# A change to a kernel

A Trainium2 kernel in raw Bass. Each change is traced through the code before it is run; then its result is given, and at the end why.

## The inputs

From the reference program:

~~~python
D_MODEL = 1024
BATCH = 1
SEQ = 512
DEPTH = 2
DEC_BATCH = 8
DEC_SEQ = 8
PAST_LEN = 4096
PAGE_SIZE = 128
HEAD_DIM = 64
RET_WIDTH = D_MODEL // 4
NSA_WIDTH = D_MODEL // 2
GDN_WIDTH = D_MODEL - RET_WIDTH - NSA_WIDTH
MIX_WIDTH = RET_WIDTH + NSA_WIDTH + GDN_WIDTH
RET_HEADS = RET_WIDTH // HEAD_DIM
NSA_HEADS = NSA_WIDTH // HEAD_DIM
NSA_KV_HEADS = 2
NSA_GROUP = NSA_HEADS // NSA_KV_HEADS
GDN_HEADS = GDN_WIDTH // HEAD_DIM
CMP_BLOCK = 32
CMP_STRIDE = 16
SEL_BLOCK = 64
N_SELECT = 16
WINDOW = 512
RET_CHUNK = 64
GDN_CHUNK = 64
CONV_WIDTH = 4
SEL_QBLK = 32
WIN_QBLK = 128
ROPE_THETA = 10000.0
EPS = 1e-6
N_CACHE_SLOTS = 4
PROJ_WIDTH = sum(w for _, w in PROJ_SPLITS)
kernel_name = 'hymba_retention_nsa_gdn_step'
_drawn_inputs = setup_inputs
def setup_inputs(seed: int = 0) -> dict:
    key = jax.random.key(seed)
    ks = jax.random.split(key, 24)
    n_pages = PAST_LEN // PAGE_SIZE
    n_used = DEC_BATCH * n_pages
    n_phys = (5 * n_used + 3) // 4
    win_buf = min(WINDOW, PAST_LEN)
    nrm = lambda k, shape, s: jax.random.normal(k, shape, jnp.float32) * s
    dt = jnp.exp(jax.random.uniform(ks[16], (DEPTH, GDN_HEADS), jnp.float32, math.log(1e-3), math.log(1e-1)))
    return {
        'x_prompt': nrm(ks[0], (BATCH, SEQ, D_MODEL), 1.0),
        'x_sample': nrm(ks[1], (DEC_BATCH, DEC_SEQ, D_MODEL), 1.0),
        'cache_nsa_kv': nrm(ks[2], (DEPTH, n_phys, PAGE_SIZE, N_CACHE_SLOTS, NSA_KV_HEADS, HEAD_DIM), 1.0),
        'page_table': jax.random.permutation(ks[3], n_phys)[:n_used].reshape(DEC_BATCH, n_pages).astype(jnp.int32),
        'state_nsa_win': nrm(ks[4], (DEPTH, DEC_BATCH, win_buf, 2, NSA_KV_HEADS, HEAD_DIM), 1.0),
        'state_ret': nrm(ks[5], (DEPTH, DEC_BATCH, RET_HEADS, HEAD_DIM, HEAD_DIM), 0.5),
        'state_gdn': nrm(ks[6], (DEPTH, DEC_BATCH, GDN_HEADS, HEAD_DIM, HEAD_DIM), 0.1),
        'state_gdn_conv': nrm(ks[7], (DEPTH, DEC_BATCH, CONV_WIDTH - 1, 3 * GDN_WIDTH), 1.0),
        'w_in': nrm(ks[8], (DEPTH, D_MODEL, PROJ_WIDTH), D_MODEL ** -0.5),
        'w_out': nrm(ks[9], (DEPTH, MIX_WIDTH, D_MODEL), MIX_WIDTH ** -0.5),
        'norm_pre': 1.0 + nrm(ks[10], (DEPTH, D_MODEL), 0.02),
        'norm_post': 1.0 + nrm(ks[11], (DEPTH, D_MODEL), 0.02),
        'ret_gn': 1.0 + nrm(ks[12], (DEPTH, RET_WIDTH), 0.02),
        'gdn_norm': 1.0 + nrm(ks[13], (DEPTH, HEAD_DIM), 0.02),
        'gdn_conv': nrm(ks[14], (DEPTH, CONV_WIDTH, 3 * GDN_WIDTH), CONV_WIDTH ** -0.5),
        'gdn_a_log': jnp.log(jax.random.uniform(ks[15], (DEPTH, GDN_HEADS), jnp.float32, 1.0, 16.0)),
        'gdn_dt_bias': dt + jnp.log(-jnp.expm1(-dt)),
        'cmp_w1': nrm(ks[17], (DEPTH, 2, CMP_BLOCK, HEAD_DIM, HEAD_DIM), (CMP_BLOCK * HEAD_DIM) ** -0.5),
        'cmp_b1': nrm(ks[18], (DEPTH, 2, HEAD_DIM), 0.02),
        'cmp_w2': nrm(ks[19], (DEPTH, 2, HEAD_DIM, HEAD_DIM), HEAD_DIM ** -0.5),
    }
def setup_inputs(seed=0):
    import zlib
    import numpy as np
    out = dict(_drawn_inputs(seed))
    spreads = {}
    factors = {'ret_gn': 12.797, 'gdn_norm': 13.052, 'cmp_b1': 37.23, 'cache_nsa_kv': 5.13}
    for name, (base, spread) in spreads.items():
        noise = np.random.default_rng([zlib.crc32(name.encode()), seed]).standard_normal(out[name].shape)
        drawn = base * np.exp(spread * noise) if base else spread * noise
        out[name] = __import__('jax').numpy.asarray(drawn.astype(out[name].dtype))
    for name, factor in factors.items():
        out[name] = (out[name] * factor).astype(out[name].dtype)
    return out
~~~

## The kernel

This version passes the check below. Parts that the changes do not touch are left out, as marked.

~~~python
import concourse.bass as bass
from concourse import mybir
from contextlib import ExitStack, contextmanager
import numpy as np
F32 = mybir.dt.float32
BF16 = mybir.dt.bfloat16
I32 = mybir.dt.int32
ALU = mybir.AluOpType
ACT = mybir.ActivationFunctionType
AX = mybir.AxisListType
D = 1024
SEQ = 512
DEPTH = 2
NB, NT = 8, 8
# ... lines 15 to 17 left out
NH, G, R = 8, 2, 4
WIN = 512
P = 128
KD = D // P
NTILE = 5
ROWS = [P, P, P, P, NB * NT]
# ... lines 24 to 40 left out
COLS = NH * NT
NKEYG = 2 * GT + 1
def constants():
# ... lines 44 to 50 left out
    pos = np.zeros((P, NTILE), np.float32)
# ... lines 52 to 106 left out
    be = np.zeros((P, GT, P))
# ... lines 108 to 122 left out
class Steps:
    def __init__(self, sem, names):
        self.sem, self.names, self.at = sem, list(names), {n: i + 1 for i, n in enumerate(names)}
        assert len(self.at) == len(self.names)
        self.next = 0
    def done(self, eng, name, ins):
        assert self.next < len(self.names) and self.names[self.next] == name, (name, self.names[self.next:self.next + 2])
        self.next += 1
        return ins.then_inc(self.sem, 1)
    def link(self, eng, name, ins):
        self.done(eng, name, ins)
        eng.wait_ge(self.sem, self.next)
    def wait(self, eng, name):
        eng.wait_ge(self.sem, self.at[name])
def b_(ap, axis, shape):
    return ap.unsqueeze(axis).broadcast_to(shape)
def build(nc, A, O):
    es = ExitStack()
    used = []
    def sb(scope, name, shape, dt=F32):
        used.append(name)
        name = name if used.count(name) == 1 else f"{name}_{used.count(name)}"
        return scope.enter_context(nc.sbuf_tensor(name, shape, dt))
    @contextmanager
    def stage(sems):
        with ExitStack() as st:
            got = [st.enter_context(nc.semaphore(n)) for n in sems]
            with nc.Block() as block:
                yield block, got
            for s in got:
                nc.gpsimd.sem_clear(s)
            nc.all_engine_barrier()
# ... lines 155 to 158 left out
    with es:
        X = sb(es, "X", [P, NTILE, D])
        MIX = sb(es, "MIX", [P, NTILE, D])
# ... lines 162 to 184 left out
        def bk(i, a=None):
            ap = bank[i][:, :]
            return ap if a is None else ap.rearrange("p (a b) -> p a b", a=a)
        with stage(["loaded", "filled"]) as (block, (loaded, filled)):
# ... lines 189 to 201 left out
        with nc.Fori(0, DEPTH) as l:
            v = dict(X=X, MIX=MIX, US=US, QRS=QRS, ones=ones, eps=eps, cf=cf, cb=cb, ident=ident, bk=bk, nc=nc, W1=W1, W2=W2, B1=B1,
                     early_columns=en, REGS=REGS)
            layer(nc, A, O, l, sb, stage, v)
        with stage(["written"]) as (block, (written,)):
# ... lines 207 to 211 left out
def layer(nc, A, O, l, sb, stage, v):
    with ExitStack() as scope:
# ... lines 214 to 216 left out
        with ExitStack() as s2:
            Y = [u[:, GQKV:GQKV + CW] for u in U]
            g_log = sb(s2, "g_log", [P, NTILE, H4])
            with ExitStack() as s3:
                project(nc, A, O, l, s3, sb, stage, v, U, Y, g_log)
            with ExitStack() as s3:
                retention(nc, A, O, l, s3, sb, stage, v, U)
            with ExitStack() as s3:
                delta(nc, A, O, l, s3, sb, stage, v, U, Y, g_log)
        with ExitStack() as s2:
            prompt_attention(nc, A, O, l, s2, sb, stage, v, U)
    with ExitStack() as scope:
        sample_attention(nc, A, O, l, scope, sb, stage, v)
    with ExitStack() as scope:
        out_project(nc, A, l, scope, sb, stage, v)
def project(nc, A, O, l, scope, sb, stage, v, U, Y, g_log):
    X, ident, bk, MIX = v['X'], v['ident'], v['bk'], v['MIX']
# ... lines 234 to 236 left out
    NC, RING = len(chunks), 4
    hT = sb(scope, "hT", [P, KD, 4 * P + 64])
    W = sb(scope, "W", [P, RING, 2, 512])
    ss = sb(scope, "ss", [P, NTILE])
# ... lines 241 to 245 left out
    sp_ = sb(scope, "sp_", [P, 3, NTILE, H4])
    nrm = sb(scope, "nrm", [P, NTILE, 8])
# ... lines 248 to 252 left out
    XP, XC = A['conv_p'], A['conv_s']
    every = range(NTILE)
    conv = lambda t: [f"{x}{t}" for x in ("c0", "c1", "c1a", "c2", "c2a", "c3", "c3a")]
    rope_n = lambda r, t: [f"{r}{x}{t}" for x in "ab12"]
    with stage(["gain", "act_s", "dve_s", "pe_s", "w_used", "proj_done", "e_act", "e_dve", "par", "raw", "shift", "rot", "outs"] +
               [f"w{i}" for i in range(RING)]) as \
            (block, (gain, act_s, dve_s, pe_s, w_used, proj_done, e_act, e_dve, par, raw, shift, rot, outs, *wsem)):
        act = Steps(act_s, [f"{n}{t}" for t in every for n in ("sq", "rt")] + ["al"] + [f"gg{t}" for t in every] + [f"bt{t}" for t in every] +
                    ["ab", "ex", "ln"] + [f"ys{t}" for t in every] + [f"gt{t}" for t in every] + [f"ng{t}" for t in every] + ["sq"] +
                    [f"rg{t}" for t in every])
        dve = Steps(dve_s, ["zero", "z1", "z2"] + [f"{n}{t}" for t in every for n in ("rs", "xn", "h0", "h1")] + ["al"] + [f"a1{t}" for t in every] +
                    ["mx"] + conv(0) + ["sg", "gl"] + sum([conv(t) for t in range(1, 5)], []) + sum([rope_n("kv", t) for t in every], []) +
                    [f"{n}{t}" for t in every for n in ("s2", "ss")] + ["rc", "q8"] + [f"nm{t}" for t in every] +
                    sum([rope_n("nq", t) + [f"nqc{t}"] for t in every], []) + sum([rope_n("rq", t) for t in every], []))
        pe = Steps(pe_s, [f"T{t}" for t in every])
        wv = A['w_in'][l].rearrange("(k p) c -> p k c", p=P)
        def have(e, c, t):
            u = c * NTILE + t
            e.wait_ge(e_dve if u % 2 else e_act, u // 2 + 1)
        def copies(e, c, engine):
            for t in every:
                u = c * NTILE + t
                if u % 2 == engine:
# ... lines 276 to 279 left out
                    else:
                        half = (b - a) // 2
                        o, i = U[t][:, a:a + half], bk(u % 8)[0:64, 0:half]
                        nc.vector.tensor_copy(o, i) if engine else nc.scalar.activation(o, i, ACT.Copy)
# ... lines 284 to 286 left out
                    else:
                        nc.scalar.activation(o, i, ACT.Copy).then_inc(e_act, 1)
        @block.sync
        def _(e):
            def weights(c, j):
                a, b = chunks[c]
                if c == 1 or c and j == RING - 1:
                    e.wait_ge(proj_done, c * NTILE)
                elif c:
                    e.wait_ge(w_used, (c - 2) * (RING - 1) + j + 1)
                e.dma_start(W[:, j, :, 0:b - a], wv[:, 2 * j:2 * j + 2, a:b]).then_inc(wsem[j], 16)
            def shifted(t):
                if t:
                    dve.wait(e, f"c3a{t-1}")
                for k in range(1, 4):
                    src = XP[3 - k + t * P:3 - k + (t + 1) * P, :] if t < 4 else XC[:, 3 - k:3 - k + NT, :]
                    e.dma_start(XS[0:ROWS[t], k - 1, :], src).then_inc(shift, 16)
# ... lines 304 to 313 left out
            e.dma_start(gpre[:, :], A['norm_pre'][l].rearrange("(k p) -> p k", p=P), allow_slow_non_contiguous=True).then_inc(gain, 16)
# ... lines 315 to 356 left out
            e.wait_ge(outs, 16 * (3 + 2 * NTILE))
            e.wait_ge(rot, 64)
        @block.scalar
        def _(e):
            for t in every:
                n = ROWS[t]
                x = xn[0:n, t % 2, :]
                if t >= 2:
                    pe.wait(e, f"T{t-2}")
                act.link(e, f"sq{t}", nc.scalar.activation(x, X[0:n, t, :], ACT.Square, accum_out=ss[0:n, t:t + 1]))
                act.link(e, f"rt{t}", nc.scalar.activation(ss[0:n, t:t + 1], ss[0:n, t:t + 1], ACT.Sqrt, scale=1.0 / D, bias=v['eps'][0:n, :]))
# ... lines 368 to 394 left out
            act.done(e, "sq", nc.scalar.activation(nrm[:, :, :], nrm[:, :, :], ACT.Sqrt, bias=v['eps'][:, :]))
# ... lines 396 to 399 left out
        def _(e):
# ... lines 401 to 403 left out
            e.wait_ge(gain, 16)
            for t in every:
                n = ROWS[t]
                act.wait(e, f"rt{t}")
                dve.link(e, f"rs{t}", nc.vector.reciprocal(ss[0:n, t:t + 1], ss[0:n, t:t + 1]))
                dve.done(e, f"xn{t}", nc.vector.tensor_scalar(xn[0:n, t % 2, :], X[0:n, t, :], ss[0:n, t:t + 1], None, ALU.mult))
                pe.wait(e, f"T{t}")
# ... lines 411 to 415 left out
            def rope(nm, t, src, dst, s, w):
                n, m = ROWS[t], w // 32
# ... lines 418 to 420 left out
                sv = src.rearrange("p s (m c) -> p s m c", c=32)
# ... lines 422 to 426 left out
            def convolve(t):
                n, y = ROWS[t], Y[t]
                e.wait_ge(shift, 48 * (t + 1))
                dve.link(e, f"c0{t}", nc.vector.tensor_tensor(y, y, cw[0:n, 3, :], ALU.mult))
# ... lines 431 to 435 left out
            for t in every:
                n = ROWS[t]
# ... lines 438 to 444 left out
            dve.done(e, "gl", nc.vector.tensor_tensor(g_log[:, :, :], sp_[:, 2, :, :], b_(alog[:, :], 1, [P, NTILE, H4]), ALU.mult))
# ... lines 446 to 458 left out
            for t in every:
                n = ROWS[t]
# ... lines 461 to 463 left out
                dve.link(e, f"ss{t}", nc.vector.tensor_reduce(nrm[0:n, t, :], tq, AX.X, ALU.add))
            act.wait(e, "sq")
            dve.link(e, "rc", nc.vector.reciprocal(nrm[:, :, :], nrm[:, :, :]))
            dve.link(e, "q8", nc.vector.tensor_scalar(nrm[:, :, 0:4], nrm[:, :, 0:4], SCALE, None, ALU.mult))
            for t in every:
                n, qk = ROWS[t], heads(Y[t][:, 0:512])
                dve.done(e, f"nm{t}", nc.vector.tensor_tensor(qk, qk, b_(nrm[0:n, t, :], 2, [n, 8, HD]), ALU.mult))
            copies(e, 6, 1)
            for t in every:
                n = ROWS[t]
# ... lines 474 to 487 left out
        def _(e):
            def transpose_rows(t):
                n = ROWS[t]
# ... lines 491 to 495 left out
                pe.done(e, f"T{t}", mm)
            def product(c, t, k):
                a, b = chunks[c]
                if t < 4:
                    return nc.tensor.matmul(bk((c * NTILE + t) % 8)[:, 0:b - a], hT[:, k, t * P:(t + 1) * P],
                                            W[:, k // 2, k % 2, 0:b - a], start=(k == 0), stop=(k == KD - 1))
                half = (b - a) // 2
                for side in range(2):
                    mm = nc.tensor.matmul(bk((c * NTILE + t) % 8)[side * 64:(side + 1) * 64, 0:half], hT[:, k, 4 * P:4 * P + 64],
                                          W[:, k // 2, k % 2, side * half:(side + 1) * half], start=(k == 0), stop=(k == KD - 1))
                return mm
            transpose_rows(0)
            for t in every:
                if t + 1 < NTILE:
# ... lines 510 to 517 left out
            for c in range(1, NC):
                for j in range(RING):
                    e.wait_ge(wsem[j], 16 * (c + 1))
                    for t in every:
                        u = c * NTILE + t
# ... lines 523 to 530 left out
def load_states(e, S, src, loaded, l):
    for h in range(H4):
        hp, o = h // 2, (h % 2) * HD
        e.dma_start(S[o:o + HD, :, hp, o:o + HD], src[l].rearrange("b h d e -> h d b e")[h]).then_inc(loaded, 16)
def retention(nc, A, O, l, scope, sb, stage, v, U):
    TILES = (0, 1, 4, 2, 3)
    ORDER = [("front", 0), ("front", 1)]
    for i in range(NTILE):
        ORDER += [("back", i)] + ([("front", i + 2)] if i + 2 < NTILE else []) + [("norm", i)]
# ... lines 540 to 551 left out
    bk, cf, ident, MIX = v['bk'], v['cf'], v['ident'], v['MIX']
    dn = ["z1", "z2"]
    pn = []
    for what, i, t in ORDER:
        if what == "front":
            dn += [f"{x}{t}" for x in ("qk", "att0", "att1", "kd")]
            dn += ["qm0", "qm1", "vm"] if t == 4 else []
            pn += [f"T{t}", f"a{t}"]
# ... lines 560 to 563 left out
        if what == "norm":
            dn += [f"{x}{t}" for x in ("m", "m2", "ce", "sq", "va", "rc", "n1", "n2", "n3")]
            dn += [f"ss{k}{j}" for k in range(4) for j in "ms"] if t == 4 else []
    with stage(["dve_s", "act_s", "pe_s", "loaded", "gl", "outs"]) as (block, (dve_s, act_s, pe_s, loaded, gl, outs)):
        dve = Steps(dve_s, dn)
        act = Steps(act_s, [f"sq{t}" for t in TILES])
        pe = Steps(pe_s, pn)
# ... lines 571 to 585 left out
        def _(e):
            for t in TILES:
                dve.wait(e, f"va{t}")
                act.done(e, f"sq{t}", nc.scalar.activation(st[0:ROWS[t], 2, :], st[0:ROWS[t], 2, :], ACT.Sqrt,
                                                           scale=1.0 / HD, bias=v['eps'][0:ROWS[t], :]))
        @block.tensor
        def _(e):
            for what, i, t in ORDER:
                u, n = U[t], ROWS[t]
                QK, ATT, KDc = QK_[:, i % 2], ATT_[:, i % 2], KDc_[:, i % 2]
                if what == "front":
# ... lines 597 to 600 left out
                    pe.done(e, f"T{t}", mm)
# ... lines 602 to 641 left out
        def _(e):
# ... lines 643 to 647 left out
            for what, i, t in ORDER:
                u, n, k = U[t], ROWS[t], int(t == 4)
                QK, ATT, KDc = QK_[:, i % 2], ATT_[:, i % 2], KDc_[:, i % 2]
                if what == "front":
                    pe.wait(e, f"T{t}")
# ... lines 653 to 682 left out
                dve.link(e, f"sq{t}", nc.vector.tensor_tensor(T1[0:n, 0:256], Ot[0:n, :], Ot[0:n, :], ALU.mult))
                dve.link(e, f"va{t}", nc.vector.tensor_reduce(st[0:n, 2, :], h3(T1[0:n, 0:256]), AX.X, ALU.add))
                act.wait(e, f"sq{t}")
# ... lines 686 to 689 left out
                if t == 4:
                    for k in range(4):
                        hp, q = divmod(k, 2)
                        t3 = T1[:, :].rearrange("p (a b) -> p a b", a=4)
                        dve.link(e, f"ss{k}m", nc.vector.tensor_tensor(t3, bk(4 + k, 4), b_(pair, 1, [P, 4, P]), ALU.mult))
                        sv = SS[:, 4 * q:4 * q + 4, hp, :]
                        dve.link(e, f"ss{k}s", nc.vector.scalar_tensor_tensor(sv, sv, cf('sdec', 2)[:, 1, hp:hp + 1], t3, ALU.mult, ALU.add))
def delta(nc, A, O, l, scope, sb, stage, v, U, Y, g_log):
# ... lines 698 to 719 left out
    gs_ = sb(scope, "gs", [P, NTILE, 7, H4])
    SL_ = sb(scope, "SL", [P, NTILE, H4, NB])
# ... lines 722 to 729 left out
    bk, cf, ident, MIX = v['bk'], v['cf'], v['ident'], v['MIX']
    heads = lambda t, i: U[t][:, i * 512:(i + 1) * 512].rearrange("p (h c) -> p h c", c=P)
    TT_, ATT_, NTt_ = ([heads(t, i) for t in range(NTILE)] for i in range(3))
    dn, pn, an = ["z1", "z2", "z3"], [], []
    ends = {}
    for what, x in ORDER:
# ... lines 736 to 748 left out
        if what == "ready0":
            dn += [f"{n}{t}" for n in ("kb", "vb", "gb", "g0", "g1", "g3", "gd", "lt", "tr", "tr2")]
            pn += [f"{n}{t}" for n in ("g", "gr", "T")]
# ... lines 752 to 765 left out
        if what == "state3":
            dn += [f"{n}{t}" for n in ("sq", "va", "rc", "n1", "n2", "n3")]
            if t == 4:
                pn += [f"su{t}"]
                dn += [f"ss{i}{j}" for i in range(4) for j in "nms"]
            an += [f"rt{t}"]
        ends[what, t] = dn[-1]
    with stage(["dve_s", "act_s", "pe_s", "loaded", "gl", "outs"]) as (block, (dve_s, act_s, pe_s, loaded, gl, outs)):
        dve, act, pe = Steps(dve_s, dn), Steps(act_s, an), Steps(pe_s, pn)
# ... lines 775 to 799 left out
        def _(e):
            for what, x in ORDER:
                if what == "level":
                    tiles, s, levels = x
                    for t in tiles if s else ():
                        n = ROWS[t]
                        pe.wait(e, f"a{t}.{s}")
                        act.done(e, f"m{t}.{s}", nc.scalar.activation(M1_[t % 2][0:n, :, 0:n], bk(4 + 2 * (t % 2), 4)[0:n, :, 0:n], ACT.Copy))
                    continue
                t = x
                n, gs = ROWS[t], gs_[:, t]
                if what == "ready0":
# ... lines 812 to 815 left out
                    src = bk(1, 4)[:, :, P - 1:P] if t < 4 else bk(1, 4)[:, :, NT - 1:64:NT]
                    act.done(e, f"sl{t}", nc.scalar.activation(SL_[:, t, :, 0:1] if t < 4 else SL_[:, t, :, :], src, ACT.Exp))
# ... lines 818 to 820 left out
                if what == "state3":
                    dve.wait(e, f"va{t}")
                    act.done(e, f"rt{t}", nc.scalar.activation(st[0:n, 2, :], st[0:n, 2, :], ACT.Sqrt, scale=1.0 / HD, bias=v['eps'][0:n, :]))
        @block.tensor
        def _(e):
            before = "z2"
            for what, x in ORDER:
                if what == "level":
                    tiles, s, levels = x
                    for t in tiles:
                        n, lane = ROWS[t], t % 2
# ... lines 832 to 836 left out
                    for t in tiles if s else ():
                        n, lane = ROWS[t], t % 2
# ... lines 839 to 849 left out
                n, k, y = ROWS[t], int(t == 4), Y[t]
# ... lines 851 to 854 left out
                if what == "ready0":
# ... lines 856 to 861 left out
                    for i in range(6):
                        src = y[:, i * P:(i + 1) * P] if i < 4 else kb[0:n, (i - 4) * P:(i - 3) * P]
                        mm = nc.tensor.transpose(bk(2 + i // 4, 4)[:, i % 4, 0:n], src, ident[0:n, 0:n])
                    pe.done(e, f"T{t}", mm)
# ... lines 866 to 912 left out
        def _(e):
# ... lines 914 to 919 left out
            def level_mask(name, t, s):
                n = ROWS[t]
                dve.link(e, name, nc.vector.tensor_tensor(NTs_[t % 2][0:n, :, 0:n], NTt_[t][0:n, :, 0:n],
                                                           b_(cf('level', P)[0:n, s, 0:n], 1, [n, H4, n]), ALU.mult))
            for what, x in ORDER:
                if what == "level":
# ... lines 926 to 933 left out
                    for t in tiles:
                        n, lane = ROWS[t], t % 2
                        T, TT = T_[lane], TT_[t]
                        eye = b_(ident[0:n, 0:n], 1, [n, H4, n])
                        if s < levels - 1:
                            pe.wait(e, f"b{t}.{s}" if s else f"a{t}.{s}")
                            dve.link(e, f"t{t}.{s}", nc.vector.tensor_tensor(T[0:n, :, 0:n], T[0:n, :, 0:n] if s else eye,
# ... lines 941 to 949 left out
                u, n, k, y = U[t], ROWS[t], int(t == 4), Y[t]
                QKT, vb, kd, NTt, ATT, gs = QKT_[:, t % SETS], vb_[:, t % SETS], kd_[:, t % SETS], NTt_[t], ATT_[t], gs_[:, t]
                hb = lambda ap: b_(ap, 2, [n, H4, HD])
                if what == "ready0":
# ... lines 954 to 964 left out
                    pe.wait(e, f"T{t}")
# ... lines 966 to 1004 left out
                if what == "state3":
                    dve.link(e, f"sq{t}", nc.vector.tensor_tensor(T1[0:n, 0:256], Ot[0:n, :], Ot[0:n, :], ALU.mult))
                    dve.link(e, f"va{t}", nc.vector.tensor_reduce(st[0:n, 2, :], h3(T1[0:n, 0:256]), AX.X, ALU.add))
                    act.wait(e, f"rt{t}")
# ... lines 1009 to 1012 left out
                    if t == 4:
                        pe.wait(e, f"su{t}")
                        for i in range(4):
# ... lines 1016 to 1018 left out
                            dve.link(e, f"ss{i}n", nc.vector.tensor_tensor(sv, sv, b_(SLp[:, hp, 4 * q:4 * q + 4], 2, [P, 4, P]), ALU.mult))
                            dve.link(e, f"ss{i}m", nc.vector.tensor_tensor(t3, bk(4 + i, 4), b_(pair, 1, [P, 4, P]), ALU.mult))
                            dve.link(e, f"ss{i}s", nc.vector.tensor_tensor(sv, sv, t3, ALU.add))
class Compress:
    RING = 4
# ... lines 1024 to 1029 left out
    def side_by_side(self, e, dve, pe, i, slot):
        if i >= self.RING:
            pe.wait(e, f"T{i-self.RING}")
# ... lines 1033 to 1035 left out
    def transposes(self, e, pe, act, dve, i):
# ... lines 1037 to 1040 left out
            mm = nc_(self.v).tensor.transpose(self.v['bk'](6 + i % 2, 4)[:, h, :],
                                              self.RP[:, i % self.RING, h, :, :].rearrange("p r d -> p (r d)"), self.v['cf']('by_place'))
        pe.done(e, f"T{i}", mm)
    def copy_out(self, e, act, pe, i):
        pe.wait(e, f"T{i}")
        act.done(e, f"X{i}", nc_(self.v).scalar.activation(
            self.columns()[:, :, :, i, :], self.v['bk'](6 + i % 2).rearrange("p (h s n) -> p s h n", h=2 * G, s=SEG // PAIRS), ACT.Copy))
# ... lines 1048 to 1071 left out
                mm = nc_(v).tensor.matmul(v['bk'](3)[:, 0:ns], v['W2'][:, kv, g, :], hs[:, g, 0:ns], start=(g == 0), stop=(g == G - 1))
# ... lines 1073 to 1075 left out
                    mm = nc_(v).tensor.matmul(v['bk'](3)[0:min(P, ns), c * P + g * HD:c * P + (g + 1) * HD],
                                              hs[:, g, c * P:min(ns, (c + 1) * P)], v['W2'][:, kv, 0, 0:HD], start=True, stop=True)
        pe.done(e, f"C{kv}", mm)
    def half_copy(self, e, act, pe, kv):
# ... lines 1080 to 1082 left out
        act.done(e, f"HT{kv}", nc_(self.v).scalar.activation(self.HT[:, 0:G * self.ns], self.v['bk'](2)[:, 0:G * self.ns], ACT.Copy))
# ... lines 1084 to 1100 left out
def prompt_attention(nc, A, O, l, scope, sb, stage, v, U):
    bk, cb, ident, MIX = v['bk'], v['cb'], v['ident'], v['MIX']
# ... lines 1103 to 1114 left out
    with stage(["dve_s", "act_s", "pe_s", "rows"]) as (block, (dve_s, act_s, pe_s, rows)):
        cp = Compress(v, 2, PG, RP, XT, HT, HS, KC, VC)
        pe = Steps(pe_s, ["T0", "T1", "H0", "J0", "C0", "H1", "J1", "C1"] + [f"{x}{t}" for t in range(4) for x in ("Tq", "Tr", "Tk")])
        act = Steps(act_s, ["X0", "X1", "HT0", "HS0", "HT1", "HS1"] + [f"Tr{t}" for t in range(4)])
        dve = Steps(dve_s, ["z1", "z2", "z3", "R0", "R1", "C0", "k0", "k1", "C1"] + [f"{x}{t}" for t in range(4) for x in ("Tq", "Tk", "Tl")])
# ... lines 1120 to 1151 left out
        def _(e):
# ... lines 1153 to 1158 left out
            for t in range(4):
                pe.wait(e, f"Tr{t}")
                act.done(e, f"Tr{t}", nc.scalar.activation(QT[:, 1, :, t * P:(t + 1) * P], bk(1, 4), ACT.Copy))
        @block.vector
        def _(e):
# ... lines 1164 to 1174 left out
            for t in range(4):
# ... lines 1176 to 1178 left out
                for g in range(G):
                    dve.done(e, f"T{'kl'[g]}{t}", nc.vector.tensor_copy(KT[g * HD:(g + 1) * HD, g, :, t * P:(t + 1) * P], bk(2, 4)[g * HD:(g + 1) * HD, 0:2, :]))
# ... lines 1181 to 1186 left out
    SUM = sb(scope, "SUM", [P, 2, NH])
# ... lines 1188 to 1192 left out
    with stage(["score", "shift", "exped", "turned", "copied_dve", "copied_act", "used", "link_s", "merged"]) as \
            (block, (score, shift, exped, turned, copied_dve, copied_act, used, link_s, merged)):
        copied = [copied_dve, copied_act]
# ... lines 1196 to 1198 left out
        def copy(e, u):
# ... lines 1200 to 1205 left out
            (nc.scalar.activation(o, i, ACT.Copy) if u % 2 else nc.vector.tensor_copy(o, i)).then_inc(copied[u % 2], 1)
        @block.tensor
        def _(e):
# ... lines 1209 to 1217 left out
            def turn(u):
                n = keys(u)
                e.wait_ge(exped, u + 1)
                if u >= 2:
                    e.wait_ge(copied[u % 2], u // 2)
# ... lines 1223 to 1226 left out
            def values(u):
                qt, br, h = units[u]
                g, n, q = h // R, keys(u), u // NH
                e.wait_ge(copied[u % 2], u // 2 + 1)
# ... lines 1231 to 1245 left out
        def _(e):
            for u in range(NU + 2):
                if u >= 2 and u % 2:
                    copy(e, u - 2)
                if u < NU:
# ... lines 1251 to 1255 left out
                    nc.scalar.activation(Pr[:, u % DEEP, 0:n], sbank(u)[:, 0:n], ACT.Exp, scale=SCALE, bias=mx[:, u % DEEP, 1:2],
                                         accum_out=SUM[:, (u // NH) % 2, h:h + 1]).then_inc(exped, 1)
# ... lines 1258 to 1260 left out
            def link(ins):
                links[0] += 1
                ins.then_inc(link_s, 1)
                e.wait_ge(link_s, links[0])
# ... lines 1265 to 1294 left out
def sample_attention(nc, A, O, l, scope, sb, stage, v):
    bk, cf, cb, ident, MIX, US = v['bk'], v['cf'], v['cb'], v['ident'], v['MIX'], v['US']
# ... lines 1297 to 1320 left out
    m1 = sb(scope, "m1", [COLS, 2])
# ... lines 1322 to 1334 left out
    with stage(["dve_s", "pe_s", "kv", "idl"]) as (block, (dve_s, pe_s, kv, idl)):
        dve = Steps(dve_s, ["z0", "z1", "z2", "z3"] + [f"q{i}{g}" for i in range(2) for g in range(G)] + ["k"])
        pe = Steps(pe_s, ["q0", "q1", "k"])
# ... lines 1338 to 1378 left out
    def step(b, attend, compress):
        sems = ["dve_s", "act_s", "pe_s"] + (["win_rows"] if attend else [])
        with stage(sems) as (block, got):
            dve_s, act_s, pe_s = got[0:3]
# ... lines 1383 to 1388 left out
            pe = Steps(pe_s, at("kt0") + two("T", 0) +
                       sum([at(f"ks{j}") + (two("T", 2 * j + 2) if j < 7 else []) + at(*AFTER.get(j, [])) for j in range(8)], []) +
                       at("smt", "snb") + co("H0", "J0", "C0", "c4", "cmt") + at("spa") + co("cnb") + at("ssb") + co("csb", "H1", "sc", "J1", "scT") +
                       at("spv") + co("C1", "cpv"))
            act = Steps(act_s, at("kt0") + two("X", 0) +
# ... lines 1394 to 1397 left out
            dve = Steps(dve_s, co("qp") + at("qb", "kn") + co(*[f"R{i}" for i in range(8)]) + S(0) + two("R", 8) + at("wx0") + two("R", 10) + S(1) +
                        at("wm", "wnd") + two("R", 12) + at("wnm", "ws0") + at("S4") + S(2) + two("R", 14) + at("wps", "wcl", "wrc") + S(3) +
                        at("wo0", "wo1", "sx0", "sx1", "sx2", "sx3", "sm", "snd", "snm", "ss0", "ss1", "ss2", "ss3", "sps") +
                        co("C0", "cx0", "cm", "cnd", "cnm", "cs0", "cps", "ccl", "crc", "pn", "pr0", "pr1") + at("scl", "src") +
# ... lines 1402 to 1462 left out
            def _(e):
                def T(i):
# ... lines 1465 to 1516 left out
                T(0)
                for j in range(8):
                    if attend:
                        key_scores(j)
                    if j < 7:
                        T(2 * j + 2)
# ... lines 1523 to 1603 left out
            def _(e):
# ... lines 1605 to 1611 left out
                def kt(j):
                    pe.wait(e, f"ks{j-1}" if j else "kt0")
                    act.done(e, f"kt{j}", nc.scalar.activation(PSg[:, 4 * j:4 * j + 4, 0:P], bk(3, 4), ACT.Copy))
# ... lines 1615 to 1617 left out
                for j in range(8):
# ... lines 1619 to 1622 left out
                    if attend and j == 1:
                        pe.wait(e, "wt")
                        act.done(e, "wt", nc.scalar.activation(PW[:, :, 0:P], bk(4, 4), ACT.Copy))
# ... lines 1626 to 1629 left out
                if attend:
                    for q in range(4):
                        dve.wait(e, f"ss{q}")
# ... lines 1633 to 1640 left out
            def _(e):
# ... lines 1642 to 1646 left out
                def biggest(a, src):
                    dve.link(e, f"{a}x0", nc.vector.tensor_reduce(MX[:, CHAIN[a][2], :], src.rearrange("p n c -> p c n"), AX.X, ALU.max))
                def to_row(a):
                    M, _, s = CHAIN[a]
                    pe.wait(e, f"{a}mt")
                    dve.link(e, f"{a}m", nc.vector.tensor_reduce(m1[:, s:s + 1], M[0:COLS, 0:P], AX.X, ALU.max))
                    dve.link(e, f"{a}nd", nc.vector.tensor_scalar(nd[:, s, :], ident[0:COLS, 0:COLS], m1[:, s:s + 1], -1.0, ALU.mult, ALU.mult))
                def shift(a, src, o, n):
# ... lines 1655 to 1657 left out
                    dve.done(e, f"{a}s0", nc.vector.tensor_tensor(PB[:, o:o + n, :], src, b_(sm[:, s, 0, :], 1, [P, n, COLS]), ALU.add))
# ... lines 1659 to 1701 left out
                if attend:
# ... lines 1703 to 1705 left out
                    outs('w', 2, here(1))
                    dve.link(e, "sx0", nc.vector.tensor_tensor(MX[:, 0, :], MQ[:, 0, :], PB[:, SEL + 2 * GT, :], ALU.max))
                    for q in range(1, 4):
                        dve.link(e, f"sx{q}", nc.vector.tensor_tensor(MX[:, 0, :], MX[:, 0, :], MQ[:, q, :], ALU.max))
                    to_row('s')
                    pe.wait(e, "snb")
                    dve.link(e, "snm", nc.vector.tensor_copy(sm[:, 0, 0, :], bk(5)[:, P:P + COLS]))
                    for q in range(4):
                        n = 8 if q < 3 else 9
                        ap = PB[:, SEL + 8 * q:SEL + 8 * q + n, :]
                        dve.done(e, f"ss{q}", nc.vector.tensor_tensor(ap, ap, b_(sm[:, 0, 0, :], 1, [P, n, COLS]), ALU.add))
                    sums('s', SEL, NKEYG)
                if compress:
                    cp.keep(e, dve, pe, 0)
                    pe.wait(e, "c4")
                    C = bk(0, 8)[:, 0:2, :]
                    biggest('c', C)
                    to_row('c')
                    shift('c', C, 0, 2)
                    sums('c', 0, 2)
                    inverse('c')
                    dve.link(e, "pn", nc.vector.tensor_tensor(PR[:, 0, :, :], PB[:, 0:2, :], b_(sm[:, 1, 3, :], 1, [P, 2, COLS]), ALU.mult))
                    for c in range(2):
                        dve.done(e, f"pr{c}", nc.vector.tensor_reduce(PR[:, 1, c, 0:16].rearrange("p (g t) -> p g t", g=G),
                                                                       PR[:, 0, c, :].rearrange("p (g r t) -> p g t r", g=G, r=R), AX.X, ALU.add))
                if attend:
                    inverse('s')
                if compress:
                    pe.wait(e, "sc")
                    dve.link(e, "sf", nc.vector.tensor_tensor(top[:, 0, 0:NBLK], bk(7)[0:16, 320:320 + NBLK], cf('force')[0:16, :], ALU.add))
                    dve.link(e, "t1", nc.vector.max(t8[:, 0, :], top[:, 0, 0:NBLK]))
                    dve.link(e, "r1", nc.vector.match_replace(top[:, 1, 0:NBLK], t8[:, 0, :], top[:, 0, 0:NBLK], -1.0))
                    dve.link(e, "t2", nc.vector.max(t8[:, 1, :], top[:, 1, 0:NBLK]))
                    dve.link(e, "r2", nc.vector.match_replace(top[:, 2, 0:NBLK], t8[:, 1, :], top[:, 1, 0:NBLK], -1.0))
                    dve.link(e, "bi", nc.vector.tensor_scalar(top[:, 1, 0:NBLK], top[:, 2, 0:NBLK], -0.5, NEG, ALU.is_gt, ALU.mult))
                if compress:
                    pe.wait(e, "scT")
                    dve.link(e, "bt", nc.vector.tensor_copy(BT[:, :].rearrange("p (g r t) -> p g r t", g=G, r=R),
                                                             bk(7)[0:HD, 400:416].rearrange("p (g t) -> p g t", g=G).unsqueeze(2).broadcast_to([HD, G, R, NT])))
                    cp.keep(e, dve, pe, 1)
                if attend:
                    outs('s', 1, here(1))
                if compress:
                    outs('c', 0, after(1))
    step(-1, False, True)
    with nc.Fori(0, NB - 1) as b:
        step(b, True, True)
    step(NB - 1, True, False)
    with stage([]) as (block, _):
        @block.sync
        def _(e):
            for s in pc_rows[0] + pc_rows[1]:
                e.wait_ge(s, 16 * (2 * NB + 1))
            for s in sel_rows[0] + sel_rows[1]:
                e.wait_ge(s, 32 * NB)
    nc.gpsimd.dma_reset()
    for s in pc_rows[0] + pc_rows[1] + sel_rows[0] + sel_rows[1]:
        nc.gpsimd.sem_clear(s)
    nc.all_engine_barrier()
    NO = sb(scope, "NOs", [64, 3, 512])
    with stage(["dve_s", "pe_s"]) as (block, (dve_s, pe_s)):
        dve = Steps(dve_s, ["m0", "m1", "a1", "m2", "a2", "mix"])
        pe = Steps(pe_s, ["t0", "t1", "t2"])
        @block.tensor
        def _(e):
            for i in range(3):
                for r in range(R):
                    mm = nc.tensor.transpose(bk(i, 4)[0:64, r, :], OT[:, i, r, :, :].rearrange("p b t -> p (b t)"), ident)
                pe.done(e, f"t{i}", mm)
        @block.vector
        def _(e):
            for i in range(3):
                pe.wait(e, f"t{i}")
                dve.link(e, f"m{i}", nc.vector.tensor_tensor(
                    NO[:, i, :].rearrange("p (g r d) -> p g r d", g=G, r=R), bk(i)[0:64, :].rearrange("p (r g d) -> p g r d", r=R, g=G),
                    US[0:64, NGATE + i * NH:NGATE + (i + 1) * NH].rearrange("p (g r) -> p g r", g=G).unsqueeze(3).broadcast_to([64, G, R, HD]), ALU.mult))
                if i:
                    dve.link(e, f"a{i}", nc.vector.tensor_tensor(NO[:, 0, :], NO[:, 0, :], NO[:, i, :], ALU.add))
            dve.link(e, "mix", nc.vector.tensor_tensor(MIX[0:64, 4, 256:768], NO[:, 0, :], US[0:64, NG:NG + 512], ALU.mult))
def out_project(nc, A, l, scope, sb, stage, v):
# ... lines 1786 to 1799 stand in the diff
            wv = A['w_out'][l].rearrange("(k p) c -> p k c", p=P)
            for h in range(2):
                e.dma_start(W[:, :, h * 512:(h + 1) * 512], wv[:, :, h * 512:(h + 1) * 512]).then_inc(w_half, 16)
        @block.tensor
        def _(e):
            for t in range(NTILE):
                n = ROWS[t]
                if t >= 2:
                    dve.wait(e, f"m1{t-2}")
# ... lines 1809 to 1825 stand in the diff
                                          start=(k == 0), stop=(k == KD - 1))
                    if k == KD - 1:
# ... lines 1828 to 1843 stand in the diff
                n = ROWS[t]
                pe.wait(e, f"T{t}")
                for h in range(2):
                    dve.done(e, f"m{h}{t}", nc.vector.tensor_copy(mT[:, 4 * h:4 * h + 4, t * P:t * P + n], bk(2 * (t % 2) + h, 4)[:, :, 0:n]))
# ... lines 1848 to 1854 stand in the diff
                dve.link(e, f"x{t}", nc.vector.tensor_tensor(X[0:n, t, :], X[0:n, t, :], y, ALU.add))
INPUTS = ['x_prompt', 'x_sample', 'cache_nsa_kv', 'page_table', 'state_nsa_win', 'state_ret', 'state_gdn', 'state_gdn_conv',
          'w_in', 'w_out', 'norm_pre', 'norm_post', 'ret_gn', 'gdn_norm', 'gdn_conv', 'gdn_a_log', 'gdn_dt_bias',
          'cmp_w1', 'cmp_b1', 'cmp_w2']
OUTPUTS = [('y_prompt', (1, SEQ, D)), ('y_sample', (NB, NT, D)),
           ('kv_prompt', (DEPTH, 1, SEQ, 4, G, HD)), ('kv_sample', (DEPTH, NB, NT, 4, G, HD)),
           ('win_prompt', (DEPTH, 1, WIN, 2, G, HD)), ('win_sample', (DEPTH, NB, WIN, 2, G, HD)),
           ('ret_prompt', (DEPTH, 1, H4, HD, HD)), ('ret_sample', (DEPTH, NB, H4, HD, HD)),
           ('gdn_prompt', (DEPTH, 1, H4, HD, HD)), ('gdn_sample', (DEPTH, NB, H4, HD, HD)),
           ('conv_prompt', (DEPTH, 1, CONV - 1, CW)), ('conv_sample', (DEPTH, NB, CONV - 1, CW))]
SCRATCH = [('conv_p', (SEQ + 3, CW)), ('conv_s', (NB, NT + 3, CW)), ('q_rot', (SEQ, 1024)), ('new_kv', (NB, NT, CW))]
def kernel(**inputs):
    import ml_dtypes
    import concourse.bacc as bacc
    from concourse.bass_utils import run_bass_kernel_spmd
    nc = bacc.Bacc("TRN2", target_bir_lowering=False, num_devices=1)
    arrays = {n: np.ascontiguousarray(inputs[n]) for n in INPUTS}
    c = constants()
    arrays['cf'] = np.concatenate([c[n] for n in KEPT], 1)
    arrays['ce'] = np.concatenate([a for n, a in c.items() if n not in KEPT], 1)
    arrays['cb'] = np.concatenate(list(bf_constants().values()), 1).astype(ml_dtypes.bfloat16)
    A = {n: nc.dram_tensor(f"in_{n}", a.shape, mybir.dt.from_np(a.dtype), kind="ExternalInput").ap() for n, a in arrays.items()}
    O = {n: nc.dram_tensor(f"out_{n}", s, F32, kind="ExternalOutput").ap() for n, s in OUTPUTS}
    for n, s in SCRATCH:
        A[n] = nc.dram_tensor(f"scratch_{n}", s, F32, kind="Internal").ap()
    build(nc, A, O)
    r = run_bass_kernel_spmd(nc, [{f"in_{n}": a for n, a in arrays.items()}], core_ids=[0])
    return tuple(r.results[0][f"out_{n}"] for n, _ in OUTPUTS)
~~~

## The check

Each version is built for the chip and then run in the instruction-level simulator with its race detector on. The run must end, and the outputs must be finite and agree with the reference within bounds. A version can fail by a data race, a semaphore race, a deadlock, NaN or inf, wrong values, a read of memory that it has not written, or a refusal by the build. The simulator fills memory that was never written with NaN and refuses most reads of bytes that still belong to an earlier tile.

## Change 1, to the kernel above

~~~diff
--- before.py
+++ after.py
@@ -1786,14 +1786,14 @@
     X, MIX, ident, bk = v['X'], v['MIX'], v['ident'], v['bk']
     mT = sb(scope, "mT", [P, KD, 4 * P + 64])
     W = sb(scope, "Wo", [P, KD, D])
-    YO = sb(scope, "YO", [P, 2, D])
+    YO = sb(scope, "YO", [P, NTILE, D])
     sq = sb(scope, "sq", [P, D])
     ss = sb(scope, "ss", [P, NTILE])
     gpost = sb(scope, "gpost", [P, D])
     with stage(["w_half", "gain", "act_s", "dve_s", "pe_s"]) as (block, (w_half, gain, act_s, dve_s, pe_s)):
-        pe = Steps(pe_s, [f"T{t}" for t in range(NTILE)] + [f"{x}{t}" for t in range(NTILE) for x in ("y0", "y1")])
+        pe = Steps(pe_s, [f"T{t}" for t in range(NTILE)] + [f"y{h}{t}" for h in range(2) for t in range(4)] + ["y04", "y14"])
         dve = Steps(dve_s, [f"{x}{t}" for t in range(NTILE) for x in ("m0", "m1")] + [f"{x}{t}" for t in range(NTILE) for x in ("rc", "g", "x")])
-        act = Steps(act_s, [f"{x}{t}" for t in range(NTILE) for x in ("c0", "c1", "sq", "rt")])
+        act = Steps(act_s, [f"c0{t}" for t in range(4)] + [f"{x}{t}" for t in range(4) for x in ("c1", "sq", "rt")] + ["c04", "c14", "sq4", "rt4"])
         @block.sync
         def _(e):
             e.dma_start(gpost[:, :], A['norm_post'][l].partition_broadcast(P)).then_inc(gain, 16)
@@ -1809,17 +1809,15 @@
                 for k in range(KD):
                     mm = nc.tensor.transpose(bk(2 * (t % 2) + k // 4, 4)[:, k % 4, 0:n], MIX[0:n, t, k * P:(k + 1) * P], ident[0:n, 0:n])
                 pe.done(e, f"T{t}", mm)
-            e.wait_ge(w_half, 32)
-            for t in range(NTILE):
-                n = ROWS[t]
-                dve.wait(e, f"m1{t}")
-                if t >= 2:
-                    act.wait(e, f"c1{t-2}")
-                for h in range(2) if t < 4 else ():
+            for h in range(2):
+                e.wait_ge(w_half, 16 * (h + 1))
+                for t in range(4):
+                    dve.wait(e, f"m1{t if h == 0 else NTILE - 1}")
                     for k in range(KD):
-                        mm = nc.tensor.matmul(bk(4 + 2 * (t % 2) + h)[0:n, :], mT[:, k, t * P:t * P + n], W[:, k, h * 512:(h + 1) * 512],
+                        mm = nc.tensor.matmul(bk(4 - 4 * h + t), mT[:, k, t * P:(t + 1) * P], W[:, k, h * 512:(h + 1) * 512],
                                               start=(k == 0), stop=(k == KD - 1))
                     pe.done(e, f"y{h}{t}", mm)
+            act.wait(e, "c01")
             for k in range(KD):
                 for h in range(2):
                     mm = nc.tensor.matmul(bk(4 + h)[h * 64:(h + 1) * 64, :], mT[:, k, 4 * P:4 * P + 64], W[:, k, h * 512:(h + 1) * 512],
@@ -1828,16 +1826,23 @@
                         pe.done(e, f"y{h}4", mm)
         @block.scalar
         def _(e):
-            for t in range(NTILE):
+            def copied(h, t):
                 n = ROWS[t]
-                if t >= 2:
-                    dve.wait(e, f"x{t-2}")
-                for h in range(2):
-                    pe.wait(e, f"y{h}{t}")
-                    act.link(e, f"c{h}{t}", nc.scalar.activation(YO[0:n, t % 2, h * 512:(h + 1) * 512],
-                                                                     bk(4 + 2 * (t % 2) + h)[0:n, :] if t < 4 else bk(4 + h)[h * 64:(h + 1) * 64, :], ACT.Copy))
-                act.link(e, f"sq{t}", nc.scalar.activation(sq[0:n, :], YO[0:n, t % 2, :], ACT.Square, accum_out=ss[0:n, t:t + 1]))
+                pe.wait(e, f"y{h}{t}")
+                src = bk(4 - 4 * h + t) if t < 4 else bk(4 + h)[h * 64:(h + 1) * 64, :]
+                act.link(e, f"c{h}{t}", nc.scalar.activation(YO[0:n, t, h * 512:(h + 1) * 512], src, ACT.Copy))
+            def rooted(t):
+                n = ROWS[t]
+                act.link(e, f"sq{t}", nc.scalar.activation(sq[0:n, :], YO[0:n, t, :], ACT.Square, accum_out=ss[0:n, t:t + 1]))
                 act.link(e, f"rt{t}", nc.scalar.activation(ss[0:n, t:t + 1], ss[0:n, t:t + 1], ACT.Sqrt, scale=1.0 / D, bias=v['eps'][0:n, :]))
+            for t in range(4):
+                copied(0, t)
+            for t in range(4):
+                copied(1, t)
+                rooted(t)
+            for h in range(2):
+                copied(h, 4)
+            rooted(4)
         @block.vector
         def _(e):
             for t in range(NTILE):
@@ -1848,7 +1853,7 @@
             e.wait_ge(gain, 16)
             for t in range(NTILE):
                 n = ROWS[t]
-                y = YO[0:n, t % 2, :]
+                y = YO[0:n, t, :]
                 act.wait(e, f"rt{t}")
                 dve.link(e, f"rc{t}", nc.vector.reciprocal(ss[0:n, t:t + 1], ss[0:n, t:t + 1]))
                 dve.link(e, f"g{t}", nc.vector.scalar_tensor_tensor(y, y, ss[0:n, t:t + 1], gpost[0:n, :], ALU.mult, ALU.mult))
~~~

### Trace

1. The diff, in order.
 - `YO` goes from `[P, 2, D]` to `[P, NTILE, D]`, so per partition 8192 bytes become 20480.
 - The `pe` names become T0..T4, y00..y03, y10..y13, y04, y14.
 - The `act` names become c00..c03, then c1/sq/rt for t = 0..3, then c04, c14, sq4, rt4.
 - Tensor: the wait `w_half, 32` becomes `16 * (h + 1)` inside a loop over h. Products go to bank 4+t for h=0 and bank t for h=1. The waits on `m1{t}` change, and `c1{t-2}` becomes one `act.wait(e, "c01")`.
 - Scalar: `copied` and `rooted` replace the tile loop, and the wait on `x{t-2}` goes.
 - Vector: `y` is read from slot t.

2. Space. Growth is 12288 bytes per partition. The local tensors of `out_project` are mT 8·576·4 = 18432, Wo 32768, YO 20480, sq 4096, gpost 4096 and ss 20, or 79892 bytes. `project` runs in the same layer with U for all five tiles, hT 18432 and W 16384 live, and U for tiles 0 to 3 is closed before this scope. The width of U and some persistent tensors are left out, so no total can be formed. Nothing printed points at the 208 KiB limit.

3. Do the `Steps` assertions hold? PE calls T0..T4 in the transpose loop. Then h=0 gives y00, y01, y02, y03 and h=1 gives y10..y13. The last k of the tile-4 loop gives y04 and then y14. That is 5+8+2 = 15 names in list order. Scalar calls c00..c03, then c10, sq0, rt0, c11, sq1, rt1 and on to rt3, then c04, c14, sq4, rt4: 4+12+4 = 20, in order. All names are distinct ("c01" is h=0, t=1, and "c10" is h=1, t=0). The build accepts them.

4. Banks for h=0. Transposes use `bk(2 * (t % 2) + k // 4, 4)`, banks 0..3, with tiles 2, 3 and 4 gated by m10, m11 and m12. Product t=0 writes bank 4, t=1 bank 5, t=3 bank 7. No transpose or vector copy in this stage uses those banks, and the previous stage ended with `all_engine_barrier`. mT for tile t is written by `m0{t}` and `m1{t}`. The wait on `m1{t}` counts both, because DVE increments are attached to instructions on a strict FIFO.

5. Banks for h=1. Product t=0 writes bank 0, last read by vector copy m04 of tile 4. Can it start before that read ends? The wait is `m1{NTILE - 1}`, so m14, the last of ten copies. Banks 2 and 3 were last read by m03/m13, which come earlier. Closed for t=0..3.

6. Tile 4. It writes bank 4 at partitions 0:64 and bank 5 at 64:128. Their prior contents are y00 and y01, read by c00 and c01. `act.wait(e, "c01")` is a wait for act_s >= 2, which scalar reaches only after both. Scalar may still be reading banks 6, 7 and 0..3, which are other banks. Each group uses a bank of its own, so its `start` clears nothing that another needs.

7. Scalar side. c0t waits y0t and reads bank 4+t. c1t waits y1t and reads bank t, which PE does not rewrite. The views `bk(...)` are [128, 512], matching YO[0:128, t, 512 columns]. Tile 4 reads 64 partitions into 64. The form `bk(5)[64:128]` to YO[0:64] is unchanged, and scalar reads PSUM legally. `sqt` is linked after c1t, and c0t was linked earlier, so both halves are written.

8. The removed wait `dve.wait(e, f"x{t-2}")` guarded slot reuse of YO. With five slots no slot is reused. Vector rewrites YO slot t only after `rt{t}`, which follows `sqt`. Column t of ss follows the same order. `sq` is rewritten by scalar alone, after a link.

9. Deadlock? PE needs c01, which needs y01, issued before it. Vector's m copies need T0..T4 only. Its later part needs rt0, which needs y10; that needs m14 and w_half 32. There is no cycle.

10. The weights. The issuing code is `for h in range(2):` with `e.dma_start(W[:, :, h * 512:(h + 1) * 512], ...).then_inc(w_half, 16)`. Nothing waits between the two, so both DMAs are in flight on one semaphore, which can hold any value up to 32. Trip h=0 now does `e.wait_ge(w_half, 16)` and reads columns 0:512 of W. Can the value 16 arise without the first DMA complete? Each DMA posts its increments from up to 16 engines that finish independently. The Trainium skill, under why a DMA increments its semaphore by 16, says that with two DMAs in flight on one semaphore a wait can be met by the later DMA's early completions, with stale partitions seen. For example, 12 increments of half 0 plus 4 of half 1 make 16.

11. Does some other line order them? Could queue order on sync stand in? The same skill page says completion is not FIFO per issuing engine. `dve.wait(e, "m10")` concerns mT, not W. The `gain` DMA has its own semaphore. The old wait for 32 was the full sum and needed no order; h=1's wait for 32 is still sound. In `project`, the weight ring uses one semaphore per slot (`wsem[j]`), and `shifted(t)` is gated by `c3a{t-1}` before its next increments, so those partial waits do not mix. Here nothing does this.

12. Weighing. Banks, names, slots and waits all close. The h=0 wait for 16 can be met by increments of either DMA. That is an ambiguity in the wait itself, present on every schedule because both DMAs are issued with no wait between them. Its consequence would be a read of W against half 0's write, a data race that rests on the same fault. The first report is expected to be the semaphore race. What speaks for a pass is only a checker that treats one queue's DMAs as finishing in order.

Verdict before the run: it fails with a semaphore race (chance of passing: 17 in 100).

### Result

The version failed with a semaphore race.

~~~text
SemaphoreRace: PE (I-9156) waits for semaphore $193 w_half >= 16, which can be met by SP (I-9104) (incremented it to 16) and also by SP (I-9109) (incremented it to 32): on hardware the wait may pass after either.
~~~

## Trying a fix

Step 10 found it: PE's (I-9156) `e.wait_ge(w_half, 16)` on $193 can be met by either SP DMA, I-9104 (to 16) or I-9109 (to 32). Each half needs its own semaphore; making SP wait between the DMAs would also do, but serialises them.

~~~diff
--- before.py
+++ after.py
@@ -1791,5 +1791,6 @@
     ss = sb(scope, "ss", [P, NTILE])
     gpost = sb(scope, "gpost", [P, D])
-    with stage(["w_half", "gain", "act_s", "dve_s", "pe_s"]) as (block, (w_half, gain, act_s, dve_s, pe_s)):
+    with stage(["w_half0", "w_half1", "gain", "act_s", "dve_s", "pe_s"]) as (block, (w_half0, w_half1, gain, act_s, dve_s, pe_s)):
+        w_half = [w_half0, w_half1]
         pe = Steps(pe_s, [f"T{t}" for t in range(NTILE)] + [f"y{h}{t}" for h in range(2) for t in range(4)] + ["y04", "y14"])
         dve = Steps(dve_s, [f"{x}{t}" for t in range(NTILE) for x in ("m0", "m1")] + [f"{x}{t}" for t in range(NTILE) for x in ("rc", "g", "x")])
@@ -1800,5 +1801,5 @@
             wv = A['w_out'][l].rearrange("(k p) c -> p k c", p=P)
             for h in range(2):
-                e.dma_start(W[:, :, h * 512:(h + 1) * 512], wv[:, :, h * 512:(h + 1) * 512]).then_inc(w_half, 16)
+                e.dma_start(W[:, :, h * 512:(h + 1) * 512], wv[:, :, h * 512:(h + 1) * 512]).then_inc(w_half[h], 16)
         @block.tensor
         def _(e):
@@ -1811,5 +1812,5 @@
                 pe.done(e, f"T{t}", mm)
             for h in range(2):
-                e.wait_ge(w_half, 16 * (h + 1))
+                e.wait_ge(w_half[h], 16)
                 for t in range(4):
                     dve.wait(e, f"m1{t if h == 0 else NTILE - 1}")
~~~

Each semaphore now takes increments from one DMA only, so 16 is its full count and proves that half of `W` landed. Tile 4 follows both waits on PE. `stage` clears both semaphores before the next layer. The new cost is one semaphore in a stage that had five; `project` opens seventeen, so the count should fit. A fault hidden behind the race is the remaining risk, but banks, slots and name order hold on a recount. Chance of passing: 93 in 100.

The patched version passed the check.

The run confirms that the semaphore race is gone and that no second fault of the check stood behind it; the patched version was not run on a chip. The patch cures the fault: `w_half[0]` and `w_half[1]` each count one load, and each wait is for its full 16. Both loads may still be in flight together, so nothing of the change is given up; the cost is one semaphore. The printed lines show no other place to mend.

## Why change 1 failed

The deciding rule is in the Trainium skill on why a DMA increments its semaphore by 16: with two DMAs in flight on one semaphore, only their full sum shows that the data landed. An increment that a wait did not count is safe when it is ordered after the wait, or after the increments that the wait counted; the second load's are ordered after neither. Before the change `e.wait_ge(w_half, 32)` counted both loads in full and left no increment over.

The fault is real on a chip too: the h=0 products may read stale columns 0:512 of `W`, as the skill reports stale partitions in one test program. Change 1 was not run on a chip.

The trace in hindsight. The verdict before the run was right. Step 10 decided it, with step 11 ruling out queue order, `m10` and the former full-sum wait. Recounted: 8192 and 20480 bytes for `YO`, 79892 bytes for the local tensors, 15 `pe` names and 20 `act` names, and `act_s` >= 2 for `c01`. Step 2 left the space total open because widths are not printed. The patched version, with the same `YO`, bank order and `c01` wait, settles for the simulator the doubts of steps 2 to 9. Step 12 named a read of `W` against its load as a consequence; the patched version does not have it, since each wait there covers one load in full.

To carry over. When a wait for the total of several DMAs on one semaphore is split into waits for parts, check for each part whether every increment that it does not count is ordered after its wait or after the increments that it counts. If one is ordered after neither, the partial count does not prove that the DMAs meant by it have landed.
